# A change to a kernel

A Trainium2 kernel in raw Bass. Each change is traced through the code before it is run; then its result is given, and at the end why.

## The inputs

From the reference program:

~~~python
D_MODEL = 1024
BATCH = 1
SEQ = 256
DEPTH = 2
GRID_W = 64
CTX_LEN = 256
N_MIXERS = 2
POOL_WINDOWS = (2, 4, 8, 16)
POOL_GROUP = D_MODEL // len(POOL_WINDOWS)
DN_HEADS = 8
DN_DK = D_MODEL // DN_HEADS
DN_DV = D_MODEL // DN_HEADS
DN_CONV = 5
DN_CHUNK = 64
DN_HK = DN_HEADS * DN_DK
DN_HV = DN_HEADS * DN_DV
DN_PROJ = 2 * DN_HK + 2 * DN_HV + 4 * DN_HEADS
N_GROUPS = 4
EXPERTS_PER_GROUP = 4
N_EXPERTS = N_GROUPS * EXPERTS_PER_GROUP
TOP_K = 2
D_EXPERT = D_MODEL // 4
DEEPNORM_ALPHA = (2.0 * DEPTH) ** 0.25
DEEPNORM_BETA = (8.0 * DEPTH) ** -0.25
LN_EPS = 1e-5
N_POOL_LAYERS = (DEPTH + 1) // 2
N_DN_LAYERS = DEPTH // 2
kernel_name = "hybrid_pool_deltanet_moe_prefix_dit"
~~~

The reference program's inputs, by name, type and shape:

~~~text
x: float32 [1, 256, 1024]
c: float32 [1, 1024]
ctx: float32 [1, 256, 1024]
c_ctx: float32 [1024]
w_mod: float32 [2, 1024, 6144]
b_mod: float32 [2, 6144]
ln_g: float32 [2, 2, 1024]
ln_b: float32 [2, 2, 1024]
pool_w: float32 [1, 4, 256, 256]
pool_scale: float32 [1, 1024]
dn_w_in: float32 [1, 1024, 4128]
dn_conv: float32 [1, 5, 3072]
dn_a_log: float32 [1, 2, 8]
dn_dt_bias: float32 [1, 2, 8]
dn_norm: float32 [1, 128]
dn_w_out: float32 [1, 1024, 1024]
w_router: float32 [1024, 16]
b_router: float32 [16]
w_gate: float32 [2, 16, 1024, 256]
w_up: float32 [2, 16, 1024, 256]
w_down: float32 [2, 16, 256, 1024]
~~~

## The kernel

This version passes the check below. Parts that the changes do not touch are left out, as marked.

~~~python
import math
from contextlib import ExitStack
import concourse.bass as bass
from concourse import mybir
F32 = mybir.dt.float32
I32 = mybir.dt.int32
U32 = mybir.dt.uint32
ALU = mybir.AluOpType
ACT = mybir.ActivationFunctionType
AXX = mybir.AxisListType.X
P = 128
D = 1024
KD = D // P
# ... lines 14 to 18 left out
MT = SEQ // HALF
XT = SEQ // P
N_GROUPS = 4
PER_GROUP = 4
N_EXPERTS = N_GROUPS * PER_GROUP
# ... lines 24 to 30 stand in the diff
WINDOWS = (2, 4, 8, 16)
NW = len(WINDOWS)
PG = D // NW
# ... lines 34 to 38 left out
BANK = 512
NCH = 6 * D // BANK
QUAD = 4
NQ = NCH // QUAD
SLOTS = 6
COL = P // QUAD
SHIFT1, SCALE1, GATE1, SHIFT2, SCALE2, GATE2 = range(6)
CONV_ROWS = TAPS * 3 * D // P
C_IDENT, C_ONES, C_UPPER, C_UPPER_IN, C_LOWER_IN, C_IOTA = 0, 3, 4, 5, 6, 7
# ... lines 48 to 50 left out
C_SLOT = 27
# ... lines 52 to 54 left out
def declare(nc, ctx):
# ... lines 56 to 58 left out
    def sb(name, shape, dt=F32):
        return ctx.enter_context(nc.sbuf_tensor(name, shape, dt))
# ... lines 61 to 67 left out
    m.ln = sb("ln_vectors", [P, 2, D])
    m.ring = sb("weight_ring", [P, 6, 2048])
    m.arena = sb("arena", [P, 14336])
    m.c_rows = sb("c_rows", [2 * KD, P])
    m.c_silu = sb("c_silu", [2 * KD, P])
    m.small = sb("small", [P, 768])
# ... lines 74 to 81 stand in the diff
    class Names:
        pass
    v = Names()
    c = m.const
    v.ident = c[:, C_IDENT * P:(C_IDENT + 1) * P]
# ... lines 87 to 92 left out
    v.pool_m = a[:, 0:8192].rearrange("p (w t n) -> p w t n", w=NW, t=MT)
    v.pool_w = a[:, 8192:10240].rearrange("p (w c n) -> p w c n", w=NW, c=PG // P)
# ... lines 95 to 123 stand in the diff
    v.w_router = s[:, 0:128].rearrange("p (k e) -> p k e", k=KD)
    v.b_router = s[:, 128:144]
    v.scores = s[:, 144:208]
    v.sel = s[:, 208:272]
    v.pairs = s[:, 272:368]
# ... lines 129 to 144 left out
        self.n, self.tiles, self.x_tiles = n, tiles, x_tiles
        self.tag = f"moe{n}_"
        self.h_base = n * MT
        self.turn_base = 2 * n * MT
def build(nc, in_x, in_c, in_ctx, in_c_ctx, in_w_mod, in_b_mod,
# ... lines 150 to 153 left out
    with ExitStack() as ctx:
# ... lines 155 to 157 left out
        def s(name):
            if name not in sems:
                sems[name] = ctx.enter_context(nc.semaphore(name))
            return sems[name]
# ... lines 162 to 170 left out
        def mod_loaded(n):
            slot = mod_slot(n)
# ... lines 173 to 175 left out
        def sp_mod_bias(sp, q):
# ... lines 177 to 181 left out
            row = in_b_mod[layer].rearrange("(q j n) -> q j n", q=NQ, j=QUAD)
# ... lines 183 to 185 left out
        def sp_mod(sp, q, k0=0, k1=KD):
# ... lines 187 to 206 left out
        def pe_mod_spread(pe, q, which):
            pe.wait_ge(s("mod_summed"), q + 1)
            for j in range(QUAD):
# ... lines 210 to 212 left out
                rows = slice(j * COL, j * COL + 2)
                pe.matmul(m.ps[:, 1 + j % 2, :], v.spread[which][rows, :], m.sums[rows, q % 2, :], start=True, stop=True
                          ).then_inc(s("mod_spread"), 1)
        def dve_mod(dve, q):
            dve.wait_ge(s("mod_mm"), KD * (q + 1))
            dve.wait_ge(s(f"mod_b{q % 2}"), 16 * QUAD * (q // 2 + 1))
            dve.tensor_tensor(m.sums[:, q % 2, :], m.ps[:, 0, :], m.sums[:, q % 2, :], ALU.add).then_inc(s("mod_summed"), 1)
        def act_mod(act, q):
            for j in range(QUAD):
                n = QUAD * (q % NQ) + j
                act.wait_ge(s("mod_spread"), QUAD * q + j + 1)
                act.copy(m.mod[:, n * BANK:(n + 1) * BANK], m.ps[:, 1 + j % 2, :]).then_inc(s("mod_ready"), 1)
        def dve_norm(dve, tag, n, xt, y, y_wait, gate, mod_next, ln_wait):
# ... lines 226 to 234 left out
            dve.scalar_tensor_tensor(out=x, in0=x, scalar=ALPHA, in1=tmp, op0=ALU.mult,
                                     op1=ALU.add).then_inc(s("ln_summed"), 1)
            dve.wait_ge(s("ln_summed"), c + 1)
            for half in range(2):
                dve.bn_stats(v.stats[:, 2 * b + half, :], x[:, half * BANK:(half + 1) * BANK]).then_inc(s("ln_stats"), 1)
# ... lines 240 to 251 left out
            dve.tensor_tensor(x, tmp, m.ln[:, 1, :], ALU.add).then_inc(s("ln_x"), 1)
            if mod_next is not None:
                dve_modulate(dve, tag, n, xt, n, mod_next)
        def dve_modulate(dve, tag, n, xt, ht, which):
# ... lines 256 to 259 left out
            dve.scalar_tensor_tensor(out=h, in0=mod_vec(which[1]), scalar=1.0, in1=m.x[:, xt, :],
                                     op0=ALU.add, op1=ALU.mult).then_inc(s("ln_h_scaled"), 1)
            dve.wait_ge(s("ln_h_scaled"), hc + 1)
            dve.tensor_tensor(h, h, mod_vec(which[0]), ALU.add).then_inc(s("ln_h"), 1)
# ... lines 264 to 282 left out
        expert_gate_up = [x.rearrange("p a (k f) -> p a k f", k=KD) for x in gate_up_flat]
        expert_down = [x.rearrange("p (c n) -> p c n", c=FC) for x in down_flat]
        def sp_expert(sp, L, e, slot):
            n = L.n * N_EXPERTS + e
            for a, w in ((0, w_gate_flat), (1, w_up_flat)):
                sp.dma_start(gate_up_flat[slot][:, a, :], w[bass.ds(n * D, D), :].rearrange("(p k) f -> p (k f)", p=P)
                             ).then_inc(s(f"expert_w{slot}"), 16)
            sp.dma_start(expert_down[slot], w_down_flat[bass.ds(n * FE, FE), :].rearrange("(c p) n -> p c n", p=P)
# ... lines 291 to 306 stand in the diff
                for slot in range(EXPERT_SLOTS):
                    e = EXPERT_SLOTS * g + slot
                    nt, tb = expert_count(sp, e)
                    sp.wait_ge(s(L.tag + "down"), tb + nt)
                    sp_expert(sp, L, e + EXPERT_SLOTS, slot)
        def pe_router(pe, L, beside=lambda: None):
            t_ = L.tag
            for n in range(2 * L.tiles):
                t, half = divmod(n, 2)
                if half == 0:
                    pe.wait_ge(s("ln_h"), L.h_base + t + 1)
                if n >= 2:
                    pe.wait_ge(s("router_hT"), L.turn_base + n - 1)
                for k in range(4):
                    mm = pe.transpose(m.ps[:, 6 + n % 2, k * P:(k + 1) * P],
                                      m.h[:, t, (4 * half + k) * P:(4 * half + k + 1) * P], v.ident)
                mm.then_inc(s("router_turned"), 1)
            pe.wait_ge(s("router_hT"), L.turn_base + 2 * L.tiles)
            pe.wait_ge(s("small_loads"), 32)
# ... lines 326 to 344 stand in the diff
                              start=(u == 0), stop=(u == t))
            pe.wait_ge(s("router_tiles"), L.n + 1)
# ... lines 347 to 359 stand in the diff
                t, half = divmod(n, 2)
# ... lines 361 to 369 stand in the diff
        def dve_router(dve, L):
            t_ = L.tag
            T, E, G, Q = L.tiles, N_EXPERTS, N_GROUPS, PER_GROUP
            def did(ins):
                route_steps[0] += 1
                ins.then_inc(s("route_step"), 1)
                return route_steps[0]
            def need(n):
                dve.wait_ge(s("route_step"), n)
# ... lines 379 to 386 left out
            pairs = v.pairs[:, 0:T * G * 6].rearrange("p (a q) -> p a q", q=6)
# ... lines 388 to 418 left out
            need(did(dve.tensor_tensor(ghot3, gsum3, gmax3, ALU.is_equal)))
# ... lines 420 to 422 left out
            dve.wait_ge(s("router_hot"), L.n + 1)
# ... lines 424 to 430 stand in the diff
            dve.tensor_scalar(v.tiles_wide, v.ones[0:E, :], v.expert_tiles, None, ALU.add).then_inc(s("router_tiles"), 1)
            wsum = v.weight_sum[:, 0:T]
# ... lines 433 to 440 stand in the diff
            need(did(dve.scalar_tensor_tensor(
                out=dest3, in0=m.ps[:, 4, T * E + E:T * E + 2 * E].unsqueeze(1).to_broadcast([P, T, E]), scalar=float(TILE),
                in1=dest3, op0=ALU.mult, op1=ALU.add)))
            need(did(dve.tensor_tensor(dest, dest, hot, ALU.mult)))
# ... lines 445 to 456 left out
            lo_hot, hi_hot = v.lo_hot[:, 0:2 * T, :], v.hi_hot[:, 0:2 * T, :]
# ... lines 458 to 468 left out
            dve.sem_inc(s("router_places"), 1)
            for c in range(2):
                masked = v.masked[:, 0:T * E].rearrange("p (t e) -> p t e", t=T)
                need(did(dve.tensor_tensor(masked, dest3, place[:, c * T:(c + 1) * T].unsqueeze(2).to_broadcast([P, T, E]),
                                           ALU.is_equal)))
                need(did(dve.tensor_tensor(masked, masked, comb3, ALU.mult)))
# ... lines 475 to 484 stand in the diff
                                      ).then_inc(s("router_table"), 1)
                else:
                    ins.then_inc(s("router_weights"), 1)
# ... lines 488 to 549 stand in the diff
                dve.tensor_copy(v.slots_T, m.ps[:, B_TURN, :].rearrange("p (k n) -> p k n", k=KD)).then_inc(s(t_ + "slots_T"), 1)
# ... lines 551 to 614 stand in the diff
            act_back(act, L, 0)
            for t in range(L.tiles):
                if t + 1 < L.tiles:
                    act_back(act, L, t + 1)
                act_norm(act, tag, t, L.x_tiles[t])
        def dve_back(dve, L, t):
            n = L.h_base + t + 1
            y = v.back[:, t, 0, :]
            dve.wait_ge(s("y_weighted"), n)
            dve.scalar_tensor_tensor(out=y, in0=v.back[:, t, 1, :], scalar=v.weights[:, 1, t:t + 1], in1=y, op0=ALU.mult,
                                     op1=ALU.add).then_inc(s("y_mixed"), 1)
            dve.wait_ge(s("y_mixed"), n)
        def pe_pool(pe, beside, between, after):
            for c in range(KD):
# ... lines 629 to 636 left out
                mm.then_inc(s("pooled"), 1)
# ... lines 638 to 644 stand in the diff
                flat = m.ps[:, 3 + 2 * (t % 2):5 + 2 * (t % 2), :].rearrange("p a n -> p (a n)")
                for w in range(NW):
                    for c in range(PG // P):
                        mm = pe.matmul(flat[:, w * PG:(w + 1) * PG], m.hT[:, 2 * w + c, t * P:(t + 1) * P],
                                       v.pool_w[:, w, c, :], start=(c == 0), stop=(c == PG // P - 1))
                mm.then_inc(s("pool_y"), 1)
                after(t)
        def act_pool(act):
            for c in range(KD):
                act.wait_ge(s("pooled"), c + 1)
                act.copy(m.hT[:, c, :], m.ps[:, 3 + c % 2, :]).then_inc(s("pooled_T"), 1)
        def pool_y(t):
            return m.ps[:, 3 + 2 * (t % 2):5 + 2 * (t % 2), :].rearrange("p a n -> p (a n)")
        TT = (CTX + SEQ) // P
# ... lines 659 to 670 left out
        gc, neg_eg, beta, bdec, g_last, gate_a, total, soft = [take(64) for _ in range(8)]
# ... lines 672 to 704 left out
        gc_dram = nc.dram_tensor("decay_rows", (TT * NV, P), F32).ap()
# ... lines 706 to 727 left out
        def act_dn_small(act):
# ... lines 729 to 731 left out
            act.dma_start(dt_b, in_dn_dt_bias[0].rearrange("d h -> (d h)").partition_broadcast(P)).then_inc(s("dn_small"), 16)
            act.dma_start(a_neg, in_dn_a_log[0].rearrange("d h -> (d h)").partition_broadcast(P)).then_inc(s("dn_small"), 16)
            act.dma_start(norm_g, in_dn_norm[0].partition_broadcast(P)).then_inc(s("dn_small"), 16)
        def sp_head(sp, h, b):
            w = in_dn_w_in[0].rearrange("(k p) n -> p k n", p=P)
            for j, c in enumerate((1, 2, 0, 3)):
                sp.dma_start(head_w[b][:, j, :, :], w[:, :, bass.ds(c * D + h * P, P)]).then_inc(s(f"head_w{b}"), 16)
# ... lines 739 to 756 left out
        def side_wait(eng, key, h, use=None):
            b, n = side(key, h, use)
            eng.wait_ge(s(f"side{b}_mm"), n + 1)
# ... lines 760 to 795 left out
        def dve_conv(dve, h, b, j):
# ... lines 797 to 804 left out
            for c in range(TAPS):
# ... lines 806 to 809 left out
                else:
                    dve.wait_ge(s("conv_step"), 3 * TAPS * (h + 1) + TAPS * j + c)
                    ins = dve.scalar_tensor_tensor(out=out, in0=src, scalar=tap, in1=out, op0=ALU.mult, op1=ALU.add)
                ins.then_inc(s("conv_step"), 1)
        def act_conv(act, h, b, j):
            act.wait_ge(s("conv_step"), 3 * TAPS * (h + 1) + TAPS * (j + 1))
            act.activation(conv_out(j, b), conv_out(j, b), ACT.Silu).then_inc(s("conv_silu"), 1)
        def pool_square(pool, h, b, j, first=False):
            pool.wait_ge(s("conv_silu"), 3 * (h + 1) + (1, 0, 3)[j])
            if not (isinstance(h, int) and h == SETUP):
                side_wait(pool, ("k_norm+", None, "q_norm+")[j], SETUP if first else h - 1)
# ... lines 821 to 850 left out
        def sp_along(sp, h):
# ... lines 852 to 854 left out
            rows = gc_dram.rearrange("(t d h) n -> h d t n", t=TT, d=2)[bass.ds(h + 1, 1)]
            for d in DIRS:
                sp.dma_start(along[:, d], rows[0, d].partition_broadcast(P)).then_inc(s("along"), 16)
        def dve_decay(dve, h):
            dve.wait_ge(s("along"), 32 * (h + 1) + 32)
            for d in DIRS:
                neg = m.const[:, (C_NEG_F + d) * P:(C_NEG_F + d + 1) * P].unsqueeze(1).to_broadcast([P, TT, P])
                dve.tensor_tensor(decay[d], along[:, d], neg, ALU.add).then_inc(s("decay_step"), 1)
# ... lines 863 to 889 left out
        def dve_nbt(dve, h, d):
            side_wait(dve, "kk+", h)
            dve.wait_ge(s("decay"), 2 * (h + 1) + d + 1)
            ins = dve.tensor_tensor(NBT[d], decay[d], bank4(6), ALU.mult)
# ... lines 894 to 901 left out
        def dve_queries(dve, h, b, first):
# ... lines 903 to 905 left out
            for d in DIRS:
                ins = dve.tensor_tensor(QK[d], decay[d][:, CT:TT, :],
# ... lines 908 to 932 left out
        def pe_inverse(pe, h, fill):
            def turn(n, d):
                pe.wait_ge(s("inv_x"), 2 * LEVELS * h + 2 * n + d + 1)
                for t in range(TT):
                    mm = pe.transpose(bank(P_bank(d) + 2)[:, t * P:(t + 1) * P], X[d][:, t, :], v.ident)
                mm.then_inc(s("inv_turned"), 1)
# ... lines 939 to 969 left out
        def dve_inverse(dve, h, fill):
            for n in range(LEVELS):
# ... lines 972 to 976 left out
                for d in DIRS:
                    if n == 0:
                        dve.wait_ge(s("inv_pm"), 2 * LEVELS * h + d + 1)
                        ins = dve.tensor_tensor(X[d], v.ident.unsqueeze(1).to_broadcast([P, TT, P]), Pm[d], ALU.subtract)
                    else:
                        dve.wait_ge(s("inv_xp"), 2 * LAST * h + 2 * n + d - 1)
                        dst, b = (X[d], 1) if n < LAST else (XTr[d], 2)
                        ins = dve.tensor_tensor(dst, dst, bank4(P_bank(d) + b), ALU.subtract)
# ... lines 985 to 1050 left out
        def act_output_rows(act, h):
            act.wait_ge(s("o_done"), h + 1)
            act.copy(o_rows, m.ps[:, 4:6, 0:P]).then_inc(s("o_rows"), 1)
# ... lines 1054 to 1056 left out
        def dve_output_squares(dve, h):
# ... lines 1058 to 1060 left out
            dve.tensor_reduce(o_ss, square, AXX, ALU.add).then_inc(s("o_squares"), 1)
# ... lines 1062 to 1080 left out
        def pe_head(pe, h, b, first=False, last=False):
            def beside(n):
# ... lines 1083 to 1094 left out
                if n == 2:
                    if first:
                        pe.sem_inc(s("side6_mm"), 1)
# ... lines 1098 to 1107 left out
        def act_head(act, h, b, first=False, last=False):
            act_rows(act, h, 0)
            def beside(n):
# ... lines 1111 to 1120 left out
                if n == 1:
                    act_conv(act, h, 1 - b, 0)
                    if first:
                        act.wait_ge(s("side6_mm"), side("out-", h)[1] + 1)
                        act.sem_inc(s("side6_read"), 1)
# ... lines 1126 to 1143 left out
        def dve_head(dve, h, b, first=False, last=False):
# ... lines 1145 to 1164 left out
        def pool_head(pool, h, b, first=False, last=False):
# ... lines 1166 to 1175 left out
        def pe_dn_setup(pe):
# ... lines 1177 to 1188 left out
            pe.transpose(bank(5)[:, 0:CONV_ROWS], conv_rows, v.ident[0:CONV_ROWS, 0:CONV_ROWS]).then_inc(s("dn_setup_mm"), 1)
# ... lines 1190 to 1193 left out
            for t in range(TT):
                mm = pe.transpose(bank(4)[:, t * 2 * NV:(t + 1) * 2 * NV], abT[:, t * P:(t + 1) * P],
# ... lines 1196 to 1207 stand in the diff
            for j in range(4):
                pe_project(pe, SETUP, 0, j)
# ... lines 1210 to 1214 left out
        def act_dn_setup(act):
            for n in range(2 * MT):
# ... lines 1217 to 1219 left out
                for seg, c in ((CTX, 0), (0, HALF)):
                    act.copy(m.hT[:, 4 * half:4 * half + 4, seg + t * HALF:seg + (t + 1) * HALF], src[:, :, c:c + HALF]
                             ).then_inc(s("dn_hT"), 1)
            act.wait_ge(s("dn_setup_mm"), 1)
            act.copy(taps[:, 0:CONV_ROWS], bank(5)[:, 0:CONV_ROWS]).then_inc(s("dn_setup_rows"), 1)
# ... lines 1225 to 1231 stand in the diff
            act.wait_ge(s("soft_step"), 1)
            act.activation(soft, soft, ACT.Exp, scale=-1.0).then_inc(s("soft_step"), 1)
# ... lines 1234 to 1236 left out
        def act_dn_exps(act):
            act.wait_ge(s("dn_setup_mm"), 5)
            act.copy(gcT, bank(5)[0:TT * NV, 0:P]).then_inc(s("dn_setup_rows"), 1)
            act.activation(neg_eg, gc, ACT.Exp).then_inc(s("exps"), 1)
            act.activation(g_last, total, ACT.Exp).then_inc(s("exps"), 1)
            act.activation(bdec, bdec, ACT.Exp).then_inc(s("exps"), 1)
# ... lines 1243 to 1250 left out
        def dve_dn_setup(dve):
# ... lines 1252 to 1258 left out
            dve.wait_ge(s("dn_small"), 16 * 5)
            dve.wait_ge(s("dn_setup_mm"), 3)
# ... lines 1261 to 1271 stand in the diff
            gc3 = gc.rearrange("p (t c) -> p t c", t=TT)
# ... lines 1273 to 1279 stand in the diff
            then(dve.tensor_tensor(bdec, bdec, beta, ALU.mult))
            dve.wait_ge(s("dn_setup_rows"), 1)
# ... lines 1282 to 1301 left out
        def ln_loads(act, layer, sub):
            act.dma_start(m.ln[:, 0, :], in_ln_g[layer, sub].partition_broadcast(P)).then_inc(s("ln_vec"), 16)
            act.dma_start(m.ln[:, 1, :], in_ln_b[layer, sub].partition_broadcast(P)).then_inc(s("ln_vec"), 16)
        @block.sync
# ... lines 1306 to 1312 stand in the diff
            sp.wait_ge(s("pooled"), KD)
# ... lines 1314 to 1350 left out
            sp.wait_ge(s("stored"), 16 * XT)
# ... lines 1352 to 1358 stand in the diff
            heads(pool, pool_head)
            pool_moe(pool, L1)
        @block.scalar
        def _(act):
            act.dma_start(m.c_rows[0:KD, :], in_c[0].rearrange("(k p) -> k p", p=P)).then_inc(s("c_loaded"), 16)
            act.dma_start(m.c_rows[KD:2 * KD, :], in_c_ctx.rearrange("(k p) -> k p", p=P)).then_inc(s("c_loaded"), 16)
# ... lines 1365 to 1371 stand in the diff
            act.wait_ge(s("c_loaded"), 32)
            act.activation(m.c_silu[:, :], m.c_rows[:, :], ACT.Silu).then_inc(s("c_silu"), 1)
# ... lines 1374 to 1406 left out
        def _(pe):
            pe.wait_ge(s("c_silu"), 1)
            pe.wait_ge(s("const"), 16)
            pe.transpose(m.ps[:, 7, 0:2 * KD], m.c_silu[:, :], v.ident[0:2 * KD, 0:2 * KD]).then_inc(s("c_turned"), 1)
# ... lines 1411 to 1435 left out
        def _(dve):
# ... lines 1437 to 1441 left out
            def first_h(tag, biased):
                dve.wait_ge(s("mod_ready"), biased)
                for t in range(MT):
                    h = m.h[:, t, :]
                    dve.scalar_tensor_tensor(out=h, in0=mod_vec(SCALE1), scalar=1.0, in1=m.x[:, t, :],
                                             op0=ALU.add, op1=ALU.mult).then_inc(s(tag + "scaled"), 1)
                    dve.wait_ge(s(tag + "scaled"), t + 1)
                    dve.tensor_tensor(h, h, mod_vec(SHIFT1), ALU.add).then_inc(s(tag + "h"), 1)
            dve_mod(dve, 0)
            dve.wait_ge(s("x_loaded"), 32)
# ... lines 1452 to 1458 stand in the diff
            for t in range(MT):
# ... lines 1460 to 1491 left out
def constants():
# ... lines 1493 to 1495 left out
    def put(at, value):
        c[:, at * P:at * P + value.shape[1]] = value
    put(C_IDENT, i == j)
    put(C_SEL_MIX, i % COL == np.where(j < HALF, 0, 1))
    put(C_SEL_LAT, (i % COL == 0) & (j >= 0))
    put(C_ONES, np.ones((P, P)))
# ... lines 1502 to 1508 stand in the diff
    put(C_IOTA, np.tile(np.arange(1, MT * P + 1), (P, 1)))
    put(C_NEG_F, np.where(i <= j, 0.0, -1e30))
    put(C_NEG_B, np.where(i >= j, 0.0, -1e30))
# ... lines 1512 to 1552 left out
~~~

## The check

Each version is built for the chip and then run in the instruction-level simulator with its race detector on. The run must end, and the outputs must be finite and agree with the reference within bounds. A version can fail by a data race, a semaphore race, a deadlock, NaN or inf, wrong values, a read of memory that it has not written, or a refusal by the build. The simulator fills memory that was never written with NaN and refuses most reads of bytes that still belong to an earlier tile.

## Change 1, to the kernel above

~~~diff
--- before.py
+++ after.py
@@ -24,7 +24,7 @@
 FE = D // 4
 FC = FE // P
 TILE = 64
-TILES = 32
+TILES = 36
 PAD = 8 * MT * P
 EXPERT_SLOTS = 4
 MAX_TILES = MT * P // TILE
@@ -74,8 +74,8 @@
     m.meta = sb("tile_counts", [P, 2 * N_EXPERTS + 1], I32)
     m.token_of = sb("token_of_slot", [TILE, TILES], U32)
     m.place_of = sb("place_of_slot", [P, TILES], U32)
-    m.row_now = sb("row_now", [TILE, 1], U32)
-    m.place_now = sb("place_now", [P, 1], U32)
+    m.row_now = sb("row_now", [TILE, 2], U32)
+    m.place_now = sb("place_now", [P, 2], U32)
     m.ps = ctx.enter_context(nc.psum_tensor("banks", [P, 8, BANK], F32))
     return m
 def columns(m):
@@ -95,29 +95,30 @@
     v.tmp = a[:, 10240:12288].rearrange("p (b n) -> p b n", b=2)
     v.pool_scale = a[:, 12288:13312]
     w = 3 * 2048
-    v.rows = a[0:TILE, w:w + D].rearrange("p (n k) -> p k n", k=KD)
-    v.rows_flat = a[0:TILE, w:w + D]
-    v.slots_T = a[:, w + 1024:w + 1536].rearrange("p (k n) -> p k n", k=KD)
-    v.gate_up = a[:, w + 1536:w + 2048].rearrange("p (f n) -> p f n", f=FC)
-    v.silu = a[:, w + 2048:w + 2176].rearrange("p (f n) -> p f n", f=FC)
-    v.hidden = a[:, w + 2176:w + 2304].rearrange("p (f n) -> p f n", f=FC)
-    v.y_tile = a[:, w + 2304:w + 2816]
+    v.rows_in = [a[0:TILE, w + u * D:w + (u + 1) * D] for u in range(2)]
+    v.rows_flat = a[0:TILE, w + 2048:w + 3072]
+    v.rows = v.rows_flat.rearrange("p (n k) -> p k n", k=KD)
+    v.slots_T = a[:, w + 3072:w + 3584].rearrange("p (k n) -> p k n", k=KD)
+    w += 3584 + 928
+    v.silu = a[:, w:w + P]
+    v.hid_rows = a[:, w + P:w + 2 * P]
+    v.hidden = a[:, w + 2 * P:w + 3 * P].rearrange("p (f n) -> p f n", f=FC)
+    v.y_tile = [a[:, w + 384 + u * BANK:w + 384 + (u + 1) * BANK] for u in range(2)]
     v.back = a[:, 0:8192].rearrange("p (t c n) -> p t c n", t=MT, c=2)
     r = 12288
     v.logits_T = a[0:N_EXPERTS, r:r + 512]
     v.lo_hot = a[:, r + 512:r + 1024].rearrange("p (j n) -> p j n", n=TILE)
-    v.hi_hot = a[:, 10240:10240 + 256].rearrange("p (j n) -> p j n", n=TILES)
-    v.dest = a[:, 10240 + 256:10240 + 320]
-    v.masked = a[:, 10240 + 320:10240 + 384]
+    v.hi_hot = a[:, 10240:10240 + 288].rearrange("p (j n) -> p j n", n=TILES)
+    v.dest = a[:, 10240 + 288:10240 + 352]
+    v.masked = a[:, 10240 + 352:10240 + 416]
     r += 128
     v.over = a[0:N_EXPERTS, r + 1408:r + 1416]
     v.expert_tiles = a[0:N_EXPERTS, r + 1416:r + 1417]
     v.tiles_wide = a[0:N_EXPERTS, r + 1424:r + 1552]
     v.place = a[:, r + 1552:r + 1560]
-    v.place_bits = a[:, r + 1664:r + 1664 + 56].bitcast(U32)
+    v.place_bits = a[:, r + 1664:r + 1664 + 24 + TILES + 4].bitcast(U32)
     v.place_parts = a[:, r + 1584:r + 1600]
     v.beaten = a[:, r + 1608:r + 1800]
-    v.fold = c[:, C_SLOT * P:C_SLOT * P + TILE]
     v.row_id = c[:, C_SLOT * P + TILE:C_SLOT * P + TILE + 2 * MT].rearrange("p (c t) -> p c t", c=2)
     v.half_id = c[:, C_SLOT * P + TILE + 2 * MT:C_SLOT * P + TILE + 2 * MT + 1]
     s = m.small
@@ -291,16 +292,16 @@
                          ).then_inc(s(f"expert_w{slot}"), 16)
         def expert_count(eng, e):
             nt = eng.value_load(m.meta[0:1, bass.ds(e, 1)], min_val=1, max_val=MAX_TILES)
-            tb = eng.value_load(m.meta[0:1, bass.ds(e + N_EXPERTS, 1)], min_val=0, max_val=TILES - 1)
+            tb = eng.value_load(m.meta[0:1, bass.ds(e + N_EXPERTS, 1)], min_val=0, max_val=32)
             return nt, tb
         def tile_total(eng):
-            return eng.value_load(m.meta[0:1, 2 * N_EXPERTS:2 * N_EXPERTS + 1], min_val=N_EXPERTS, max_val=TILES - 1)
+            return eng.value_load(m.meta[0:1, 2 * N_EXPERTS:2 * N_EXPERTS + 1], min_val=N_EXPERTS, max_val=32)
         def sp_moe_first(sp, L):
             for slot in range(2):
                 sp_expert(sp, L, slot, slot)
         def sp_moe(sp, L):
             sp.wait_ge(s("h_stored"), 16 * (L.h_base + L.tiles))
-            sp.wait_ge(s("router_logits"), L.n + 1)
+            sp.wait_ge(s("router_mm"), 5 * L.n + 1)
             sp_expert(sp, L, 3, 3)
             sp.wait_ge(s("router_meta"), L.n + 1)
             with sp.Fori(0, N_EXPERTS // EXPERT_SLOTS - 1) as g:
@@ -326,19 +327,19 @@
             for k in range(KD):
                 mm = pe.matmul(m.ps[0:N_EXPERTS, 4, 0:L.tiles * P], v.w_router[:, k, :],
                                m.hT[:, k, 0:L.tiles * P], start=(k == 0), stop=(k == KD - 1))
-            mm.then_inc(s("router_logits"), 1)
+            mm.then_inc(s("router_mm"), 1)
             pe.wait_ge(s("router_logits_T"), L.n + 1)
             for t in range(L.tiles):
                 mm = pe.transpose(m.ps[:, 5, t * N_EXPERTS:(t + 1) * N_EXPERTS], v.logits_T[:, t * P:(t + 1) * P],
                                   v.ident[0:N_EXPERTS, 0:N_EXPERTS])
-            mm.then_inc(s("router_logit_rows"), 1)
+            mm.then_inc(s("router_mm"), 1)
             beside()
             T, E = L.tiles, N_EXPERTS
             hot = v.hot.rearrange("p (t e) -> p t e", e=E)
             pe.wait_ge(s("router_hot"), L.n + 1)
             for t in range(T):
                 mm = pe.matmul(m.ps[0:E, 5, T * E:T * E + 1], hot[:, t, :], v.ones[:, 0:1], start=(t == 0), stop=(t == T - 1))
-            mm.then_inc(s("router_counts"), 1)
+            mm.then_inc(s("router_mm"), 1)
             for t in range(T):
                 for u in range(t + 1):
                     pe.matmul(m.ps[:, 4, t * E:(t + 1) * E], v.upper if u == t else v.ones, hot[:, u, :],
@@ -347,13 +348,13 @@
             pe.matmul(m.ps[:, 4, T * E:T * E + E], v.tiles_wide, v.ident[0:E, 0:E], start=True, stop=True)
             pe.matmul(m.ps[:, 4, T * E + E:T * E + 2 * E], v.tiles_wide, v.upper[0:E, 0:E], start=True, stop=True)
             pe.matmul(m.ps[:, 4, T * E + 2 * E:T * E + 2 * E + 1], v.tiles_wide, v.ones[0:E, 0:1], start=True, stop=True
-                      ).then_inc(s("router_before"), 1)
+                      ).then_inc(s("router_mm"), 1)
             pe.wait_ge(s("router_places"), L.n + 1)
             for j in range(2 * T):
                 for h in range(2):
                     mm = pe.matmul(m.ps[h * TILE:(h + 1) * TILE, 5, 0:TILES], v.lo_hot[:, j, :], v.hi_hot[:, j, :],
                                    start=(j == 0), stop=(j == 2 * T - 1))
-            mm.then_inc(s("router_tokens"), 1)
+            mm.then_inc(s("router_mm"), 1)
         def act_router(act, L):
             t_ = L.tag
             for n in range(2 * L.tiles):
@@ -361,9 +362,9 @@
                 act.wait_ge(s("router_turned"), L.turn_base + n + 1)
                 act.copy(m.hT[:, 4 * half:4 * half + 4, t * P:(t + 1) * P],
                          m.ps[:, 6 + n % 2, :].rearrange("p (k n) -> p k n", k=4)).then_inc(s("router_hT"), 1)
-            act.wait_ge(s("router_logits"), L.n + 1)
+            act.wait_ge(s("router_mm"), 5 * L.n + 1)
             act.copy(v.logits_T[:, 0:L.tiles * P], m.ps[0:N_EXPERTS, 4, 0:L.tiles * P]).then_inc(s("router_logits_T"), 1)
-            act.wait_ge(s("router_logit_rows"), L.n + 1)
+            act.wait_ge(s("router_mm"), 5 * L.n + 2)
             act.activation(v.scores[:, 0:L.tiles * N_EXPERTS], m.ps[:, 5, 0:L.tiles * N_EXPERTS],
                            ACT.Sigmoid).then_inc(s("router_scores"), 1)
         route_steps = [0]
@@ -424,7 +425,7 @@
             comb = v.combine[:, 0:T * E]
             comb3 = comb.rearrange("p (t e) -> p t e", t=T)
             n = did(dve.tensor_tensor(comb, scores, hot, ALU.mult))
-            dve.wait_ge(s("router_counts"), L.n + 1)
+            dve.wait_ge(s("router_mm"), 5 * L.n + 3)
             need(did(dve.tensor_scalar(v.over, v.const_iota[0:E, TILE - 1:8 * TILE:TILE], m.ps[0:E, 5, T * E:T * E + 1], None,
                                        ALU.is_lt)))
             need(did(dve.tensor_reduce(v.expert_tiles, v.over, AXX, ALU.add)))
@@ -433,8 +434,14 @@
             need(did(dve.tensor_reduce(wsum, comb3, AXX, ALU.add)))
             need(did(dve.reciprocal(wsum, wsum)))
             did(dve.tensor_tensor(comb3, comb3, wsum.unsqueeze(2).to_broadcast([P, T, E]), ALU.mult))
-            dve.wait_ge(s("router_before"), L.n + 1)
-            dve.tensor_copy(m.meta[:, :], m.ps[:, 4, T * E:T * E + 2 * E + 1]).then_inc(s("router_meta"), 1)
+            dve.wait_ge(s("router_mm"), 5 * L.n + 4)
+            odd = v.place_bits[:, 24 + TILES:25 + TILES].bitcast(I32)
+            total = m.meta[:, 2 * E:2 * E + 1]
+            need(did(dve.tensor_copy(m.meta[:, :], m.ps[:, 4, T * E:T * E + 2 * E + 1])))
+            need(did(dve.tensor_scalar(odd, total, 1, None, ALU.bitwise_and)))
+            did(dve.tensor_tensor(total, total, odd, ALU.add))
+            need(did(dve.tensor_tensor(m.meta[:, E - 1:E], m.meta[:, E - 1:E], odd, ALU.add)))
+            dve.sem_inc(s("router_meta"), 1)
             dest = v.dest[:, 0:T * E]
             dest3 = dest.rearrange("p (t e) -> p t e", t=T)
             need(did(dve.tensor_scalar(dest, m.ps[:, 4, 0:T * E], 1.0, None, ALU.add)))
@@ -475,10 +482,10 @@
                 ins = dve.tensor_reduce(v.weights[:, c, 0:T], masked, AXX, ALU.add)
                 if c == 0:
                     need(did(ins))
-                    dve.wait_ge(s("router_tokens"), L.n + 1)
+                    dve.wait_ge(s("router_mm"), 5 * L.n + 5)
                     table = v.place_bits[0:TILE, 24:24 + TILES]
                     need(did(dve.tensor_scalar(table, m.ps[0:TILE, 5, 0:TILES], float(PAD), None, ALU.add)))
-                    dve.tensor_scalar(m.row_now[:, :], table[:, 0:1], MT * P - 1, None, ALU.bitwise_and
+                    dve.tensor_scalar(m.row_now[:, :], table[:, 0:2], MT * P - 1, None, ALU.bitwise_and
                                       ).then_inc(s("router_table"), 1)
                     dve.tensor_scalar(m.token_of[:, :], table, MT * P - 1, None, ALU.bitwise_and).then_inc(s("router_table"), 1)
                     dve.tensor_scalar(m.place_of[:, :], m.ps[:, 5, 0:TILES], 2.0, v.half_id, ALU.mult, ALU.add
@@ -488,62 +495,72 @@
         h_dram = nc.dram_tensor("h_of_tokens", (MT * P, D), F32).ap()
         y_dram = nc.dram_tensor("y_of_tokens", (2 * MT * P, D), F32).ap()
         y_halves = y_dram.rearrange("r (h n) -> (r h) n", h=2)
-        B_GU, B_SUM, B_TURN, B_DOWN = (0, 1), (2, 3), 6, 7
+        B_GU, B_HID, B_TURN, B_DOWN = 0, 2, 6, 7
         def pe_moe(pe, L):
             t_ = L.tag
-            def turn(sem):
-                for k in range(KD):
+            def turn(k0, k1):
+                for k in range(k0, k1):
                     mm = pe.transpose(m.ps[:, B_TURN, k * TILE:(k + 1) * TILE], v.rows[:, k, :], v.ident[0:TILE, 0:TILE])
-                mm.then_inc(s(sem), 1)
+                return mm
             def column_half(bank, h):
                 return m.ps[h * TILE:(h + 1) * TILE, bank, :]
-            pe.wait_ge(s(t_ + "rows"), 16)
-            turn("turned_first")
+            pe.wait_ge(s(t_ + "rows_copied"), 1)
+            turn(0, KD).then_inc(s("turned_first"), 1)
             pe.wait_ge(s("router_meta"), L.n + 1)
-            with pe.Fori(0, N_EXPERTS // EXPERT_SLOTS) as g:
-                for slot in range(EXPERT_SLOTS):
-                    w_gu, w_d = expert_gate_up[slot], expert_down[slot]
-                    nt, tb = expert_count(pe, EXPERT_SLOTS * g + slot)
-                    with pe.Fori(0, nt) as i:
-                        q = tb + i
-                        pe.wait_ge(s(f"expert_w{slot}"), 48 * g + 48 * (EXPERT_SLOTS * L.n + 1))
-                        pe.wait_ge(s(t_ + "slots_T"), q + 1)
-                        for f in range(FC):
-                            for k in range(KD // 2):
-                                for h in range(2):
-                                    kk = h * (KD // 2) + k
-                                    mm = pe.matmul(column_half(B_GU[f], h)[:, 0:2 * P], v.slots_T[:, kk, :],
-                                                   w_gu[:, :, kk, f * P:(f + 1) * P], start=(k == 0), stop=(k == KD // 2 - 1))
-                            mm.then_inc(s(t_ + "gate_up"), 1)
-                        def summed(f):
-                            pe.wait_ge(s(t_ + "parts"), 2 * q + f + 1)
-                            for a in range(2):
-                                mm = pe.matmul(m.ps[:, B_SUM[f], a * TILE:(a + 1) * TILE], v.gate_up[:, f, a * P:(a + 1) * P],
-                                               v.fold, start=True, stop=True)
-                            mm.then_inc(s(t_ + "summed"), 1)
-                        pe.wait_ge(s(t_ + "rows"), 16 * q + 32)
-                        summed(0)
-                        turn(t_ + "turned")
-                        summed(1)
-                        for f in range(FC):
-                            pe.wait_ge(s(t_ + "hidden"), 2 * q + f + 1)
-                            for h in range(2):
-                                mm = pe.matmul(column_half(B_DOWN, h), v.hidden[:, f, :], w_d[:, f, h * BANK:(h + 1) * BANK],
-                                               start=(f == 0), stop=(f == FC - 1))
-                        mm.then_inc(s(t_ + "down"), 1)
+            nt, tb = expert_count(pe, 0)
+            for e in range(N_EXPERTS):
+                slot = e % EXPERT_SLOTS
+                w_gu, w_d = expert_gate_up[slot], expert_down[slot]
+                with pe.Fori(0, nt) as i:
+                    q = tb + i
+                    pe.wait_ge(s(f"expert_w{slot}"), 48 * (e // EXPERT_SLOTS) + 48 * (EXPERT_SLOTS * L.n + 1))
+                    pe.wait_ge(s(t_ + "slots_T"), q + 1)
+                    for k in range(KD):
+                        for h in range(2):
+                            mm = pe.matmul(column_half(B_GU, h)[:, 0:2 * P], v.slots_T[:, k, :], w_gu[:, :, k, h * P:(h + 1) * P],
+                                           start=(k == 0), stop=(k == KD - 1))
+                    mm.then_inc(s(t_ + "gate_up"), 1)
+                    if e + 1 < N_EXPERTS:
+                        after = expert_count(pe, e + 1)
+                    turn(0, KD // 2)
+                    pe.wait_ge(s(t_ + "hid_rows"), q + 1)
+                    pe.transpose(m.ps[:, B_HID, 0:P], v.hid_rows, v.ident).then_inc(s(t_ + "hid_turned"), 1)
+                    turn(KD // 2, KD).then_inc(s(t_ + "turned"), 1)
+                    pe.wait_ge(s(t_ + "hidden"), q + 1)
+                    for f in range(FC):
+                        for h in range(2):
+                            mm = pe.matmul(column_half(B_DOWN, h), v.hidden[:, f, :], w_d[:, f, h * BANK:(h + 1) * BANK],
+                                           start=(f == 0), stop=(f == FC - 1))
+                    mm.then_inc(s(t_ + "down"), 1)
+                nt, tb = after
         def act_moe(act, L):
             t_ = L.tag
-            act.sem_inc(s(t_ + "y_free"), 1)
             act.activation(m.c_silu[:, :], m.c_rows[:, :], ACT.Silu)
+            def copied(u):
+                act.copy(v.rows_flat, v.rows_in[u]).then_inc(s(t_ + "rows_copied"), 1)
+            def tile(j, u, first=False):
+                q = 2 * j + u
+                act.wait_ge(s(t_ + "gate_up"), q + 1)
+                act.activation(v.silu, m.ps[:, B_GU, 0:P], ACT.Silu).then_inc(s(t_ + "silu"), 1)
+                act.wait_ge(s(t_ + "turned"), q + 1)
+                act.wait_ge(s(t_ + f"rows{u}"), 16 * j + 32)
+                copied(u)
+                act.wait_ge(s(t_ + "down"), q + 1)
+                if not first:
+                    act.wait_ge(s(t_ + f"y_stored{u}"), 16 * j)
+                act.copy(v.y_tile[u], m.ps[:, B_DOWN, :]).then_inc(s(t_ + f"y_tile{u}"), 1)
+            act.wait_ge(s(t_ + "rows0"), 16)
+            copied(0)
+            act.wait_ge(s("turned_first"), L.n + 1)
+            act.wait_ge(s(t_ + "rows1"), 16)
+            copied(1)
             act.wait_ge(s("router_meta"), L.n + 1)
-            total = tile_total(act)
-            with act.Fori(0, total) as q:
-                for f in range(FC):
-                    act.wait_ge(s(t_ + "summed"), 2 * q + f + 1)
-                    act.activation(v.silu[:, f, :], m.ps[:, B_SUM[f], 0:TILE], ACT.Silu).then_inc(s(t_ + "silu"), 1)
-                act.wait_ge(s(t_ + "down"), q + 1)
-                act.wait_ge(s(t_ + "y_free"), q + 1)
-                act.copy(v.y_tile, m.ps[:, B_DOWN, :]).then_inc(s(t_ + "y_tile"), 1)
+            pairs = tile_total(act) // 2
+            tile(0, 0, True)
+            tile(0, 1, True)
+            with act.Fori(1, pairs) as j:
+                tile(j, 0)
+                tile(j, 1)
         def dve_moe(dve, L):
             t_ = L.tag
             def turned():
@@ -551,64 +568,59 @@
             dve.wait_ge(s("turned_first"), L.n + 1)
             turned()
             with dve.Fori(0, tile_total(dve)) as q:
-                def times(f):
-                    dve.wait_ge(s(t_ + "silu"), 2 * q + f + 1)
-                    dve.tensor_tensor(v.hidden[:, f, :], v.silu[:, f, :], m.ps[:, B_SUM[f], TILE:2 * TILE], ALU.mult
-                                      ).then_inc(s(t_ + "hidden"), 1)
-                for f in range(FC):
-                    dve.wait_ge(s(t_ + "gate_up"), 2 * q + f + 1)
-                    dve.tensor_copy(v.gate_up[:, f, :], m.ps[:, B_GU[f], 0:2 * P]).then_inc(s(t_ + "parts"), 1)
-                times(0)
+                dve.wait_ge(s(t_ + "silu"), q + 1)
+                dve.tensor_tensor(v.hid_rows, v.silu, m.ps[:, B_GU, P:2 * P], ALU.mult).then_inc(s(t_ + "hid_rows"), 1)
+                dve.wait_ge(s(t_ + "hid_turned"), q + 1)
+                dve.tensor_copy(v.hidden.rearrange("p f n -> p (f n)"), m.ps[:, B_HID, 0:P]).then_inc(s(t_ + "hidden"), 1)
                 dve.wait_ge(s(t_ + "turned"), q + 1)
                 turned()
-                times(1)
         def pool_moe(pool, L):
             t_ = L.tag
             for t in range(L.tiles):
                 pool.wait_ge(s("ln_h"), L.h_base + t + 1)
                 pool.dma_start(h_dram[t * P:(t + 1) * P, :], m.h[:, t, :]).then_inc(s("h_stored"), 16)
             pool.wait_ge(s("router_table"), 3 * L.n + 3)
-            def rows():
-                pool.indirect_dma_start(v.rows_flat, None, h_dram, bass.IndirectOffsetOnAxis(m.row_now[:, :], 0)
-                                        ).then_inc(s(t_ + "rows"), 16)
+            def rows(u):
+                pool.indirect_dma_start(v.rows_in[u], None, h_dram, bass.IndirectOffsetOnAxis(m.row_now[:, u:u + 1], 0)
+                                        ).then_inc(s(t_ + f"rows{u}"), 16)
             pool.wait_ge(s("h_stored"), 16 * (L.h_base + L.tiles))
-            rows()
-            pool.wait_ge(s(t_ + "rows"), 16)
-            pool.tensor_copy(m.row_now[:, :], m.token_of[:, 1:2]).then_inc(s("row_first"), 1)
-            pool.wait_ge(s("row_first"), L.n + 1)
-            pool.wait_ge(s("turned_first"), L.n + 1)
-            rows()
+            rows(0)
+            rows(1)
             pool.wait_ge(s("router_meta"), L.n + 1)
-            total = tile_total(pool)
+            pairs = tile_total(pool) // 2
             last_row = pool.to_reg(4 * MT * P - 1)
-            def store(n):
-                pool.wait_ge(s("router_table"), 3 * L.n + 3)
-                pool.wait_ge(s(t_ + "place_now"), n)
-                pool.wait_ge(s(t_ + "y_tile"), n)
-                pool.indirect_dma_start(y_halves, bass.IndirectOffsetOnAxis(m.place_now[:, :], 0), v.y_tile, None,
-                                        bounds_check=last_row, oob_is_err=False).then_inc(s(t_ + "y_stored"), 16)
-            with pool.Fori(1, total) as q:
-                pool.wait_ge(s(t_ + "rows"), 16 * q + 16)
-                pool.tensor_copy(m.row_now[:, :], m.token_of[:, bass.ds(q + 1, 1)]).then_inc(s(t_ + "row_now"), 1)
-                pool.tensor_copy(m.place_now[:, :], m.place_of[:, bass.ds(q - 1, 1)]).then_inc(s(t_ + "place_now"), 1)
-                pool.wait_ge(s("h_stored"), 16 * (L.h_base + L.tiles))
-                pool.wait_ge(s(t_ + "row_now"), q)
-                pool.wait_ge(s(t_ + "turned"), q)
-                rows()
-                store(q)
-                pool.wait_ge(s(t_ + "y_stored"), 16 * q)
-                pool.sem_inc(s(t_ + "y_free"), 1)
-            pool.tensor_copy(m.place_now[:, :], m.place_of[:, bass.ds(total - 1, 1)]).then_inc(s(t_ + "place_now"), 1)
-            store(total)
+            def pair(j, first=False):
+                for u in range(2):
+                    pool.wait_ge(s(t_ + "rows_copied"), 2 * j + u - 1)
+                    pool.tensor_copy(m.row_now[:, u:u + 1], m.token_of[:, bass.ds(2 * j + u, 1)]).then_inc(s(t_ + f"row_now{u}"), 1)
+                    pool.wait_ge(s("h_stored"), 16 * (L.h_base + L.tiles))
+                    pool.wait_ge(s(t_ + f"row_now{u}"), j)
+                    rows(u)
+                    if not first:
+                        pool.wait_ge(s(t_ + f"y_stored{u}"), 16 * j - 16)
+                    pool.tensor_copy(m.place_now[:, u:u + 1], m.place_of[:, bass.ds(2 * j + u - 2, 1)]
+                                     ).then_inc(s(t_ + f"place_now{u}"), 1)
+                    pool.wait_ge(s("router_table"), 3 * L.n + 3)
+                    pool.wait_ge(s(t_ + f"place_now{u}"), j)
+                    pool.wait_ge(s(t_ + f"y_tile{u}"), j)
+                    pool.indirect_dma_start(y_halves, bass.IndirectOffsetOnAxis(m.place_now[:, u:u + 1], 0), v.y_tile[u], None,
+                                            bounds_check=last_row, oob_is_err=False).then_inc(s(t_ + f"y_stored{u}"), 16)
+            pair(1, True)
+            with pool.Fori(2, pairs + 1) as j:
+                pair(j)
         def sp_back(sp, L):
-            sp.wait_ge(s(L.tag + "y_stored"), 16 * tile_total(sp))
+            pairs = tile_total(sp) // 2
+            for u in range(2):
+                sp.wait_ge(s(L.tag + f"y_stored{u}"), 16 * pairs)
             for t in range(L.tiles):
+                if t >= 2:
+                    sp.wait_ge(s("y_weighted"), L.h_base + t - 1)
                 for c in range(2):
                     row = (c * MT + t) * P
-                    sp.dma_start(v.back[:, t, c, :], y_dram[row:row + P, :]).then_inc(s(f"y_back{t}"), 16)
+                    sp.dma_start(v.back[:, t, c, :], y_dram[row:row + P, :]).then_inc(s(f"y_back{t % 2}"), 16)
         def act_back(act, L, t):
             act.wait_ge(s("router_weights"), L.n + 1)
-            act.wait_ge(s(f"y_back{t}"), 32 * (L.n + 1))
+            act.wait_ge(s(f"y_back{t % 2}"), 32 * (2 * L.n + t // 2 + 1))
             act.activation(v.back[:, t, 0, :], v.back[:, t, 0, :], ACT.Identity, scale=v.weights[:, 0, t:t + 1]
                            ).then_inc(s("y_weighted"), 1)
         def act_moe_norms(act, L, tag):
@@ -638,7 +650,7 @@
                 beside(c)
             between()
             pe.wait_ge(s("pooled_T"), KD)
-            pe.wait_ge(s("pool_w"), 16)
+            pe.wait_ge(s("pool_vectors"), 32)
             for t in range(MT):
                 if t >= 2:
                     pe.wait_ge(s("ln_gated"), t - 1)
@@ -1196,12 +1208,12 @@
                                   v.ident[0:2 * NV, 0:2 * NV])
             mm.then_inc(s("dn_setup_mm"), 1)
         def pe_dn_cumulate(pe):
-            pe.wait_ge(s("log_decay"), 1)
+            pe.wait_ge(s("dn_gates"), 2)
             W = TT * NV
             pe.matmul(bank(3)[:, 0:W], v.upper_in, gate_a, start=True, stop=True)
             pe.matmul(bank(3)[:, W:2 * W], v.lower_in, gate_a, start=True, stop=True)
             pe.matmul(bank(3)[:, 2 * W:3 * W], v.ones, gate_a, start=True, stop=True).then_inc(s("dn_setup_mm"), 1)
-            pe.wait_ge(s("cum_rows"), 1)
+            pe.wait_ge(s("dn_gates"), 3)
             pe.wait_ge(s("dn_setup_rows"), 1)
             pe.transpose(bank(5)[0:W, 0:P], gc, v.ident).then_inc(s("dn_setup_mm"), 1)
         def pe_dn_first(pe, beside):
@@ -1225,7 +1237,7 @@
             act.wait_ge(s("dn_setup_mm"), 2)
             act.copy(abT, m.ps[0:2 * NV, 3, :]).then_inc(s("dn_setup_rows"), 1)
             ab = bank(4)[:, 0:TT * 2 * NV].rearrange("p (t c) -> p t c", t=TT)
-            act.wait_ge(s("gate_a"), 1)
+            act.wait_ge(s("dn_gates"), 1)
             act.activation(beta.rearrange("p (t c) -> p t c", t=TT), ab[:, :, NV:2 * NV], ACT.Sigmoid
                            ).then_inc(s("dn_setup_rows"), 1)
             act.activation(soft, gate_a, ACT.Abs).then_inc(s("soft_step"), 1)
@@ -1261,11 +1273,11 @@
             ab = bank(4)[:, 0:TT * 2 * NV].rearrange("p (t c) -> p t c", t=TT)
             g3 = gate_a.rearrange("p (t c) -> p t c", t=TT)
             dve.tensor_tensor(g3, ab[:, :, 0:NV], dt_b.unsqueeze(1).to_broadcast([P, TT, NV]), ALU.add
-                              ).then_inc(s("gate_a"), 1)
+                              ).then_inc(s("dn_gates"), 1)
             dve.wait_ge(s("soft_step"), 4)
             then(dve.scalar_tensor_tensor(out=gate_a, in0=gate_a, scalar=0.0, in1=soft, op0=ALU.max, op1=ALU.add))
             dve.scalar_tensor_tensor(out=g3, in0=g3, scalar=-1.0, in1=a_neg.unsqueeze(1).to_broadcast([P, TT, NV]),
-                                     op0=ALU.mult, op1=ALU.mult).then_inc(s("log_decay"), 1)
+                                     op0=ALU.mult, op1=ALU.mult).then_inc(s("dn_gates"), 1)
             dve.wait_ge(s("dn_setup_mm"), 4)
             W = TT * NV
             three = bank(3)[:, 0:3 * W].rearrange("p (a t c) -> p a t c", a=3, t=TT)
@@ -1273,7 +1285,7 @@
             for d in DIRS:
                 then(dve.tensor_copy(gc3[:, :, d * HEADS:(d + 1) * HEADS], three[:, d, :, d * HEADS:(d + 1) * HEADS]))
             then(dve.tensor_copy(total, bank(3)[:, 2 * W:3 * W]))
-            dve.tensor_tensor(bdec, total, gc, ALU.subtract).then_inc(s("cum_rows"), 1)
+            dve.tensor_tensor(bdec, total, gc, ALU.subtract).then_inc(s("dn_gates"), 1)
             dve.wait_ge(s("exps"), 3)
             dve.wait_ge(s("dn_setup_rows"), 3)
             then(dve.tensor_scalar(neg_eg, neg_eg, -1.0, None, ALU.mult))
@@ -1306,7 +1318,7 @@
         def _(sp):
             sp_mod(sp, 0)
             sp.dma_start(v.pool_m, in_pool_m.rearrange("p w (t n) -> p w t n", t=MT)).then_inc(s("pool_m"), 16)
-            sp.dma_start(v.pool_w, in_pool_w[0].rearrange("w (c p) d -> p w c d", p=P)).then_inc(s("pool_w"), 16)
+            sp.dma_start(v.pool_w, in_pool_w[0].rearrange("w (c p) d -> p w c d", p=P)).then_inc(s("pool_vectors"), 16)
             sp.dma_start(m.const[:, EARLY:], in_const[:, EARLY:]).then_inc(s("const_rest"), 16)
             for q in range(1, NQ + 1):
                 sp_mod(sp, q)
@@ -1352,7 +1364,7 @@
         @block.gpsimd
         def _(pool):
             pool_moe(pool, L0)
-            pool.wait_ge(s("cum_rows"), 1)
+            pool.wait_ge(s("dn_gates"), 3)
             pool.wait_ge(s("x_moved"), 32)
             pool_square(pool, SETUP, 0, 0)
             pool_square(pool, SETUP, 0, 2)
@@ -1365,7 +1377,7 @@
             act.dma_start(m.const[:, 0:EARLY], in_const[:, 0:EARLY]).then_inc(s("const"), 16)
             act.dma_start(m.x[0:HALF, :, :], in_x[0].rearrange("(t p) d -> p t d", p=HALF)).then_inc(s("x_loaded"), 16)
             act.dma_start(m.x[HALF:P, :, :], in_ctx[0].rearrange("(t p) d -> p t d", p=HALF)).then_inc(s("x_loaded"), 16)
-            act.dma_start(v.pool_scale, in_pool_scale[0].partition_broadcast(P)).then_inc(s("pool_scale"), 16)
+            act.dma_start(v.pool_scale, in_pool_scale[0].partition_broadcast(P)).then_inc(s("pool_vectors"), 16)
             ln_loads(act, 0, 0)
             act.dma_start(v.w_router, in_w_router.rearrange("(k p) e -> p k e", p=P)).then_inc(s("small_loads"), 16)
             act.dma_start(v.b_router, in_b_router.partition_broadcast(P)).then_inc(s("small_loads"), 16)
@@ -1452,7 +1464,7 @@
             first_h("in0_", 4)
             dve_mod(dve, 1)
             dve.wait_ge(s("mod_ready"), 6)
-            dve.wait_ge(s("pool_scale"), 16)
+            dve.wait_ge(s("pool_vectors"), 32)
             dve.tensor_tensor(mod_vec(GATE1), mod_vec(GATE1), v.pool_scale, ALU.mult).then_inc(s("pool_gate"), 1)
             dve.wait_ge(s("pool_gate"), 1)
             dve.wait_ge(s("const_rest"), 16)
@@ -1502,7 +1514,6 @@
     put(C_UPPER, i < j)
     put(C_UPPER_IN, i <= j)
     put(C_LOWER_IN, i >= j)
-    put(C_SLOT, i % TILE == j[:, 0:TILE])
     ids = C_SLOT * P + TILE
     c[:, ids:ids + 2 * MT] = i + P * np.arange(2 * MT)[None, :] - PAD
     c[:, ids + 2 * MT] = 2 * PAD + (np.arange(P) >= TILE)
~~~

### Trace

1. Hunks in order.
 - `TILES` goes from 32 to 36. This resizes `token_of`, `place_of` and `hi_hot`. `row_now` and `place_now` get 2 columns.
 - Arena columns: two `rows_in` buffers, a separate `rows_flat`, `slots_T`, `silu`, `hid_rows`, `hidden`, two `y_tile`. `dest`, `masked` and `place_bits` move or grow, and `fold` goes.
 - `expert_count` and `tile_total` get a max of 32.
 - Router semaphores merge into `router_mm`, 5 per layer.
 - Router: `meta` total made even through `odd`, with the last expert's count raised. `row_now` gets two table columns.
 - `pe_moe`: banks 0, 2, 6, 7, experts unrolled, the turn split in two halves.
 - `act_moe`: copies rows into `rows_flat`, works in pairs. `dve_moe`: one product, one copy of the turned hidden.
 - `pool_moe`: pairs, semaphores per parity. `sp_back` and `act_back`: `y_back{t%2}`.
 - `pool_w` and `pool_scale` merge into `pool_vectors`. `gate_a`, `log_decay` and `cum_rows` merge into `dn_gates`. The `C_SLOT` fold constant goes.

2. Arena columns, with w = 6144. `rows_in` takes 6144..8192, `rows_flat` 8192..9216, `slots_T` 9216..9728. Then w = 10656: `silu` to 10784, `hid_rows` to 10912, `hidden` to 11040, `y_tile` to 11552 and 12064. Do the router buffers touch them? `hi_hot` is 10240..10528, `dest` ..10592, `masked` ..10656, ending where `silu` begins. `place_bits` starts at 12416 + 1664 = 14080 and is 64 wide, ending at 14144 of 14336. The table takes 24..60 of it and `odd` is column 60. Closed.

3. Tile count. Each expert has at least one tile, with 1024 assignments over 16 experts, so at most 31 tiles, and 32 after rounding. The highest prefetched token column is 2·16 + 1 = 33, inside 36. `odd` is written after `need(did(... tensor_copy(m.meta ...)))`, and both additions come after its own `need`. `dve.sem_inc(s("router_meta"), 1)` follows the last `need`, so the increment is behind completed writes. Slots come from PSUM, not from the altered `meta`, and `tb` of expert 15 is unchanged. Closed.

4. `router_mm`: logits 1, logit rows 2, counts 3, before 4, tokens 5, all incremented by PE. The waits use `5 * L.n + 1` to `+ 5`, matching each place. `dn_gates` has three DVE increments in program order, with waits 1, 2, 3. `pool_vectors` gets 16 + 16, and both printed waits ask for 32, so no partial sum is taken for a particular DMA. Closed.

5. Mathematics of the tile. `matmul(column_half(B_GU, h)[:, 0:2 * P], v.slots_T[:, k, :], w_gu[:, :, k, h*P:...])` gives 64 partitions by 256 columns (gate 128, up 128) for hidden half h. Does the second half's `start` clear the first's bits? The PSUM page of the Trainium skill gives the cleared region as bank × quadrants written; h = 0 writes quadrants 0 and 1, h = 1 quadrants 2 and 3. No clearing across. `hid_rows` is [128, 128], and its transpose gives columns (f, token), which is `hidden`'s layout. The down matmul has K = 128, M = 64, N = 512. Closed.

6. Bank reuse. Bank 0 at tile q+1 is written after PE waited `hidden >= q + 1`, which follows the DVE product and ACT's silu. Bank 7 at tile q+1 comes after `hidden >= q + 2`, which needs silu q+1, issued behind ACT's `y_tile` copy of q. Bank 6 is turned only after `slots_T >= q + 1`, the DVE's read of the former contents. Bank 2 is written after `hid_rows >= q + 1`, and DVE's previous copy was covered by `hidden`. Closed.

7. `rows_flat`. Writer: `act.copy(v.rows_flat, v.rows_in[u]).then_inc(s(t_ + "rows_copied"), 1)`. Reader: PE's `turn`, through `v.rows`. Which PE waits cover the copies? The printed `pe_moe` has exactly one: `pe.wait_ge(s(t_ + "rows_copied"), 1)` before the first turn. The removed body had `pe.wait_ge(s(t_ + "rows"), 16 * q + 32)` before its turn; the new loop has nothing in its place.
 Does another chain supply the order? By hand, q = 0:
 - ACT: `copied(0)` (count 1), wait `turned_first`, wait `rows1 >= 16`, `copied(1)` (count 2), then wait `router_meta`.
 - DVE: wait `turned_first`, copy bank 6, `slots_T` = 1. It does not wait on ACT's second copy.
 - PE: `turned_first`, wait `router_meta`, wait `expert_w0 >= 48`, wait `slots_T >= 1`, gate/up matmuls, `turn(0, KD // 2)`.
 `router_meta` comes from DVE and `expert_w0` from SP's DMAs. None follows `copied(1)`. PE therefore reads `rows_flat`, partitions 0..63, while ACT may be writing tile 1's rows there. This pair is unordered.

8. Is the second half also loose? `turn(KD // 2, KD)` follows `hid_rows >= 1`, after ACT's `silu`, which ACT issues after `copied(1)` on a strict FIFO queue. That half is ordered, and only the first half is exposed.
 q = 1: PE holds `slots_T >= 2` (from `turned >= 1`), then gate/up, then turn. ACT after `turned >= 1` still waits `rows0 >= 32` before copying tile 2. Both proceed from `turned >= 1` with no link. A middle tile q = 8 has the same shape, with ACT waiting `rows0 >= 16*4 + 32`; the gather's late landing could even leave tile 8's old rows in place. The last tile turns surplus rows but races too. The writer's other direction is safe: `act.wait_ge(s(t_ + "turned"), q + 1)` precedes each copy in `tile`, and the wait on `turned_first` precedes the opening `copied(1)`.

9. Pool side. At j = 1, u = 0, `rows_copied >= 1` means ACT has read `rows_in[0]` and gather 0 has finished with `row_now`. At u = 1, `>= 2`. `place_now` is rewritten from j = 2 after `y_stored{u} >= 16*j - 16`. ACT overwrites `y_tile[u]` after `16 * j`. The final surplus gathers are consumed by ACT before its last `y_tile`, hence before `sp_back` reuses 6144..8192. Closed.

10. `sp_back`: t = 2 waits `y_weighted >= h_base + 1`, so tile 0's 32 have been consumed before `y_back0` rises again; ACT then asks for 64 at t = 2. Layer 1 starts at 64 + 32. Closed. No circular wait appears in tile 0 or tile 1.

11. PE's `after = expert_count(pe, e + 1)` sits inside a runtime loop and its values are used after it. With every `nt >= 1` the loads execute. The Trainium skill does not say how many registers are available, so no build refusal is derived.

12. Weighing. The one definite fault is the missing order between ACT's copy into `rows_flat` and PE's `turn(0, KD // 2)`, first met at tile 0 of the first MoE and repeated on every tile. No schedule supplies the missing edge, so the race detector should report it even where the bytes arrive in time. Wrong values would be only a consequence. The forecast is a data race on `rows_flat` in SBUF.

Verdict before the run: it fails with a data race (chance of passing: 5 in 100).

### Result

The version failed with a data race.

~~~text
RaceCondition: Single-core race (core 0)
READ(arena) without proper synchronization with prior op WRITE(arena) which is Activation instruction #58, but this READ is only synchronized with Activation instructions through #57.
Prior Instruction I-1196 : ACT TensorCopy wait:S[moe0_rows1]>=16 out=[dt.float32@arena_set+8192:[[14336, 64], [1, 1024]]] in=[dt.float32@arena_set+7168:[[14336, 64], [1, 1024]]]  update:S[moe0_rows_copied]++1
Current Instruction I-2325 :  PE Matmult out=[dt.float32@banks_set+3072:[[4096, 128], [1, 64]]] in=[dt.float32@const_set:[[3584, 64], [1, 64]], dt.float32@arena_set+8192:[[14336, 64], [8, 128]]] start_tensor_calc=True stop_tensor_calc=True is_transpose=True tile_size=(64, 128) tile_position=(0, 0) 
~~~

## Trying a fix

Step 7 found this: `I-1196` is `copied(1)`, reading `rows_in[1]` at 7168 and writing `rows_flat` at 8192; `I-2325` is the first half turn into bank 6 (3072). The turn at tile q needs `rows_copied` at q + 2, a wait placed after the gate/up matmuls.

~~~diff
--- before.py
+++ after.py
@@ -523,4 +523,5 @@
                     if e + 1 < N_EXPERTS:
                         after = expert_count(pe, e + 1)
+                    pe.wait_ge(s(t_ + "rows_copied"), q + 2)
                     turn(0, KD // 2)
                     pe.wait_ge(s(t_ + "hid_rows"), q + 1)
~~~

Tile 0 waits for count 2, and tile q for the copy ACT makes in tile q - 1, before its wait on `down`, so no circle arises. The last tile needs total + 1 of total + 2 copies. The main risk is a second fault hidden so far: two `y_halves` stores of different parity in flight, or left-out uses of arena columns up to 12064 that the new layout now covers. Passing is the likelier end. Chance of passing: 77 in 100.

The patched version passed the check.

The pass confirms the missing edge and that neither hidden fault named in the forecast stops the check; the patched version was not run on a chip. The patch cures the fault. It gives up only the overlap of the first half turn with a late ACT copy, and gate/up stays free. DVE could instead wait for `rows_copied` before each `turned()`, which would hold gate/up back too. No hunk was tested alone.

## Why change 1 failed

The deciding rule is in the Trainium skill's architecture page: engines are independent, only semaphores order them, and unsynchronised access to the same memory is a real hazard. Before the change, `pe.wait_ge(s(t_ + "rows"), 16 * q + 32)` protected the turn, since the gather wrote `rows_flat` directly. A chip could turn stale or mixed rows (not run).

The trace in hindsight. The forecast was right. Step 7 decided it, with the missing wait at tile 0. One part of step 8 is false: "A middle tile q = 8 has the same shape, with ACT waiting `rows0 >= 16*4 + 32`". That wait gates the copy of tile 10, which comes after `turned >= 9`, hence after PE's turn in tile 8. The copy that races there is tile 9's, made in ACT's tile 7 after `rows1 >= 16*3 + 32` = 80. Step 11 left the register count open; the build, which already let the failing version run, settles it. The pass of the patched version settles deadlock and values in the simulator. Step 10's second use of `y_back0` in layer 0 rests on a tile count of `L0` whose lines are left out.

To carry over. When a DMA destination gains an intermediate copy by another engine, check that every read of the copy, in every iteration, is ordered after the copy that writes the data it reads. A wait on the copy's semaphore with that iteration's count does this; so does another chain of waits that follows the copy, as `hid_rows` does for the second half turn.
